# A change to a kernel

A Trainium2 kernel in Tile. Each change is traced through the code before it is run; then its result is given, and at the end why.

## The inputs

From the reference program:

~~~python
D_MODEL = 1024
BATCH = 1
SEQ = 256
DEPTH = 2
PLE_DIM = 256
N_EVEN = (DEPTH + 1) // 2
N_ODD = DEPTH // 2
D_CONV_A = D_MODEL // 2
CONV_A_WIDTH = 3
GDN_HEADS = 4
GDN_DK = D_MODEL // 8
GDN_DV = D_MODEL // 8
GDN_CONV_WIDTH = 4
GDN_CHUNK = 64
DIFF_HEADS = 4
DIFF_DH = D_MODEL // 16
DIFF_QBLK = 128
NUM_BUCKETS = 32
MAX_DISTANCE = 128
D_CONF = D_MODEL // 2
CONF_WIDTH = 31
D_FF = 11 * D_MODEL // 4
N_EXPERTS = 8
TOP_K = 2
D_FF_EXPERT = 7 * D_MODEL // 2
MOE_BLOCK = 256
EPS = 1e-6
EV_WIDTHS = (D_CONV_A, D_CONV_A, D_CONV_A,
             GDN_HEADS * GDN_DK, GDN_HEADS * GDN_DK, GDN_HEADS * GDN_DV,
             GDN_HEADS * GDN_DV, GDN_HEADS, GDN_HEADS)
EV_IN = 3 * D_CONV_A + 2 * GDN_HEADS * GDN_DK + 2 * GDN_HEADS * GDN_DV + 2 * GDN_HEADS
EV_OUT = D_CONV_A + GDN_HEADS * GDN_DV
OD_WIDTHS = (DIFF_HEADS * 2 * DIFF_DH, DIFF_HEADS * 2 * DIFF_DH, DIFF_HEADS * 2 * DIFF_DH, 2 * D_CONF)
OD_IN = 3 * DIFF_HEADS * 2 * DIFF_DH + 2 * D_CONF
~~~

The reference program's inputs, by name, type and shape:

~~~text
x: float32 [1, 256, 1024]
p: float32 [2, 1, 256, 256]
norm_mix_g: float32 [2, 1024]
norm_ffn_g: float32 [2, 1024]
norm_ple_g: float32 [2, 1024]
final_norm_g: float32 [1024]
ev_w_in: float32 [1, 1024, 3592]
ev_conv_a: float32 [1, 3, 512]
ev_gdn_conv: float32 [1, 4, 1536]
ev_gdn_A_log: float32 [1, 4]
ev_gdn_dt_bias: float32 [1, 4]
ev_gdn_norm_g: float32 [1, 128]
ev_w_out: float32 [1, 1024, 1024]
od_w_in: float32 [1, 1024, 2560]
od_lambda: float32 [1, 4, 64]
od_diff_norm_g: float32 [1, 128]
od_conf_dw_w: float32 [1, 31, 512]
od_conf_dw_b: float32 [1, 512]
od_conf_ln_g: float32 [1, 512]
od_conf_ln_b: float32 [1, 512]
od_w_out: float32 [1, 1024, 1024]
rel_bias: float32 [32, 4]
ffn_w_gate_up: float32 [1, 1024, 5632]
ffn_w_down: float32 [1, 2816, 1024]
moe_router: float32 [1, 1024, 8]
moe_w_gate_up: float32 [1, 8, 1024, 7168]
moe_w_down: float32 [1, 8, 3584, 1024]
ple_w_proj: float32 [2, 256, 1024]
ple_w_gate: float32 [2, 1024, 1024]
~~~

## The kernel

This version passes the check below. Parts that the changes do not touch are left out, as marked.

~~~python
import math
from contextlib import ExitStack
import concourse.bass as bass
import concourse.tile as tile
from concourse import mybir
from concourse._compat import with_exitstack
F32 = mybir.dt.float32
F32R = mybir.dt.float32r
I32 = mybir.dt.int32
AF = mybir.ActivationFunctionType
ALU = mybir.AluOpType
AX = mybir.AxisListType
MUL, ADD, SUB, MAX = ALU.mult, ALU.add, ALU.subtract, ALU.max
P = 128
D = 1024
T = 256
NB = 2
KT = D // P
EPS = 1e-6
DFF = 2816
DFE = 3584
NE = 8
LEVELS = (2, 4, 8, 16, 32, 64)
BL = 384
NEG = -1.0e30
LAMBDA_INIT = 0.8 - 0.6 * math.exp(-0.3)
# ... lines 27 to 33 left out
    c0 = c[:, C_L0:]
# ... lines 35 to 43 left out
    oh = np.zeros((33, BL), np.float32)
# ... lines 45 to 53 left out
_COLUMNS = [("norm_mix_g", "mix"), ("norm_ffn_g", "ffn"), ("norm_ple_g", "ple"), ("ev_conv_a", "conva"), ("ev_gdn_conv", "gconv"),
            ("od_conf_dw_w", "dw"), ("od_conf_dw_b", "cb"), ("od_conf_ln_g", "lng"), ("od_conf_ln_b", "lnb")]
_ROWS = ["ev_gdn_dt_bias", "ev_gdn_A_log", "ev_gdn_norm_g", "od_diff_norm_g", "od_lambda", "final_norm_g"]
_SMALL = [n for n, _ in _COLUMNS] + _ROWS
AT = {"mix": 0, "ffn": 16, "ple": 32, "conva": 48, "gconv": 60, "dw": 108, "cb": 232, "lng": 236, "lnb": 240}
N_COL = 244
N_ROW = (4 + 4 + 128, 128 + 256, 1024)
def pack_small(given):
    import numpy as np
    cols = np.concatenate([np.asarray(given[n]).reshape(-1, P) for n, _ in _COLUMNS], 0)
    row = np.concatenate([np.asarray(given[n]).reshape(1, -1) for n in _ROWS], 1)
    return np.ascontiguousarray(cols.T), row
# ... lines 66 to 71 left out
):
    nc = tc.nc
    pe, act, dve, pool, sync = nc.tensor, nc.scalar, nc.vector, nc.gpsimd, nc.sync
    cp = ctx.enter_context(tc.tile_pool(name="cp", bufs=1))
    wr = ctx.enter_context(tc.tile_pool(name="wr", bufs=1))
    gp = ctx.enter_context(tc.tile_pool(name="gp", bufs=1))
    ar = ctx.enter_context(tc.tile_pool(name="ar", bufs=1))
    dr = ctx.enter_context(tc.tile_pool(name="dr", bufs=1, space=bass.MemoryType.DRAM))
    ps = ctx.enter_context(tc.tile_pool(name="ps", bufs=1, space=bass.MemoryType.PSUM))
    def pa(name, shape=(P, 512)):
        return ps.tile(list(shape), F32, tag="a", name=name, bufs=4)
    def s2(name, shape, dt=F32):
        return ar.tile(list(shape), dt, tag="s2", name=name, bufs=S2_BUFS)
    def py(name, shape=(P, 512)):
        return ps.tile(list(shape), F32, tag="y", name=name, bufs=2)
    def pt(name, shape=(P, 512)):
        return ps.tile(list(shape), F32, tag="t", name=name, bufs=2)
    h = cp.tile([P, NB, D], F32, name="h")
    xv = x.rearrange("o (b p) d -> p (o b) d", p=P)
    cst = cp.tile([P, C_L0], F32, name="cst")
    prm = cp.tile([P, N_COL], F32, name="prm")
# ... lines 93 to 96 left out
    ident = cst[:, C_ID : C_ID + P]
    stU = cst[:, C_STU : C_STU + P]
    iota = cst[:, C_IO : C_IO + P]
    iota8 = cst[:, C_IO8 : C_IO8 + NE]
    ones = cp.tile([P, P], F32, name="ones")
    pool.memset(ones, 1.0)
    pool.memset(ar.tile([P, PAD], F32, name="pad"), 0.0)
    def pcol(name, i):
        at = AT[name] + i
        return prm[:, at : at + 1]
    def wsplit(raw, name):
        n, per = raw.shape[1], math.prod(raw.shape[2:])
        step = max(1, min(n, SPL_COLS // per))
        res = []
        for i in range(0, n, step):
            shape = [P, min(step, n - i)] + list(raw.shape[2:])
            wh = wr.tile(shape, F32R, tag="wh", name=f"h_{name}_{i}", bufs=SPL_BUFS)
            wl = wr.tile(shape, F32R, tag="wl", name=f"l_{name}_{i}", bufs=SPL_BUFS)
            last["wcopy"] = act.copy(wh, raw[:, i : i + step])
            last["wsplit"] = dve.tensor_tensor(wl, raw[:, i : i + step], wh.bitcast(F32), SUB)
            res += [(wh[:, j], wl[:, j]) for j in range(shape[1])]
        return res
    early, last = {}, {}
    def after(*names):
        stack = ExitStack()
        for n in names:
            stack.enter_context(tc.issue_after(last[n].ins))
        return stack
    def wraw(view, shape, name, tag=None):
        raw = early.pop(name, None)
        if raw is None:
            if tag:
                raw = gp.tile([P] + list(shape), F32, tag=tag, name=f"r_{name}", bufs=XT_BUFS)
            else:
                raw = wr.tile([P] + list(shape), F32, tag="raw", name=f"r_{name}", bufs=RAW_BUFS)
            sync.dma_start(raw, view)
        return raw
    def wload(view, shape, name, tag=None):
        return wsplit(wraw(view, shape, name, tag), name)
    def mm(o, a, b, start, stop, shared=False):
        last["mm"] = pe.matmul(o, a, b, start=start, stop=stop, skip_group_check=shared)
    def mm3(o, a, b, start, stop, shared=False):
        mm(o, a[0], b[0], start, False, shared)
        mm(o, a[0], b[1], False, False, shared)
        mm(o, a[1], b[0], False, stop, shared)
    def mm3s(triples, start, stop):
        for o, a, b in triples:
            mm(o, a[0], b[0], start, False)
        for o, a, b in triples:
            mm(o, a[1], b[0], False, False)
        for o, a, b in triples:
            mm(o, a[0], b[1], False, stop)
    def parts(shape, tag, name, pool_, bufs=1):
        return (pool_.tile(shape, F32R, tag=tag + "h", name=name + "h", bufs=bufs),
                pool_.tile(shape, F32R, tag=tag + "l", name=name + "l", bufs=bufs))
    def split(dst, src, scale=None):
        if scale is None:
            last["high"] = act.copy(dst[0], src)
            last["split"] = dve.tensor_tensor(dst[1], src, dst[0].bitcast(F32), SUB)
        else:
            last["high"] = act.activation(dst[0], src, AF.Copy, scale=scale)
            last["split"] = dve.scalar_tensor_tensor(dst[1], src, scale, dst[0].bitcast(F32), MUL, SUB)
    def sub2(pr, *idx):
        return pr[0][idx], pr[1][idx]
    uid = [0]
    def rsqrt(v, n):
        uid[0] += 1
        y = gp.tile([P, n], F32, tag=f"rq{n}", name=f"rq{uid[0]}", bufs=2)
        t = gp.tile([P, n], F32, tag=f"rt{n}", name=f"rt{uid[0]}", bufs=2)
        dve.tensor_scalar(t.bitcast(I32), v.bitcast(I32), 1, None, ALU.logical_shift_right)
        dve.tensor_scalar(y.bitcast(I32), t.bitcast(I32), -1, 0x5F3759DF, MUL, ADD)
        for _ in range(3):
            dve.scalar_tensor_tensor(t, y, -0.5, y, MUL, MUL)
            dve.tensor_tensor(t, t, v, MUL)
            last["rsqrt"] = dve.scalar_tensor_tensor(y, t, 1.5, y, ADD, MUL)
        return y
    HALF = (slice(0, 512), slice(512, 1024))
    BLOCKS = [(b, n) for b in range(NB) for n in range(2)]
    PIECES = [(b, c, 512) for c in (0, 512) for b in range(NB)]
    def sum_sq(ss, name, b, i):
        junk = s2(f"jk_{name}{b}{i}", [P, 512])
        act.activation(junk, h[:, b, HALF[i]], AF.Square, accum_out=ss[:, i : i + 1])
    def inv_root(ss, name, n):
        m = gp.tile([P, n], F32, tag=f"ms{n}", name=f"ms_{name}", bufs=2)
        ss = ss.rearrange("q (b i) -> q b i", i=2)
        dve.tensor_tensor(m, ss[:, :, 0], ss[:, :, 1], ADD)
        dve.tensor_scalar(m, m, 1.0 / D, EPS, MUL, ADD)
        return rsqrt(m, n)
    def inv_rms(name, b):
        ss = gp.tile([P, 2], F32, tag="ss", name=f"ss_{name}{b}", bufs=2)
        for i in range(2):
            sum_sq(ss, name, b, i)
        return inv_root(ss, f"{name}{b}", 1)
    def transpose_h(gname, k):
        q = (pt, py)[k // 4](f"nt_{gname}_{k}", (P, 2, T))
        for b in range(NB):
            for j in range(2):
                pe.transpose(q[:, j, b * P : (b + 1) * P], h[:, b, (k + j) * P : (k + j + 1) * P], ident)
        return q
    def gained(xT, gname, k):
        q = transpose_h(gname, k)
        for j in range(2):
            split(sub2(xT, slice(None), k + j), q[:, j, :], scale=pcol(gname[:3], 8 * int(gname[3]) + k + j))
    def late_norm_T(gname):
        xT = parts([P, KT, T], "xT", f"x_{gname}", gp, bufs=XT_BUFS)
        for k in range(0, KT, 2):
            gained(xT, gname, k)
        return xT, [inv_rms(gname, b) for b in range(NB)]
    def halves_norm_T(gname):
        xT = parts([P, KT, T], "xT", f"x_{gname}", gp, bufs=XT_BUFS)
        ss = gp.tile([P, NB * 2], F32, name=f"ss_{gname}")
        def half_done(i):
            for k in (4 * i, 4 * i + 2):
                gained(xT, gname, k)
            last[gname, i, "high"], last[gname, i, "low"] = last["high"], last["split"]
            for b in range(NB):
                sum_sq(ss[:, 2 * b : 2 * b + 2], gname, b, i)
        def roots():
            rr = inv_root(ss, gname, NB)
            return [rr[:, b : b + 1] for b in range(NB)]
        return xT, half_done, roots
    def spread(r, name):
        q = pt(f"sp_{name}", (P, T))
        for b in range(NB):
            mm(q[:, b * P : (b + 1) * P], r[b].to_broadcast([P, P]), ident, True, True)
        rB = gp.tile([P, T], F32, tag="rB", name=f"rB_{name}")
        act.copy(rB, q)
        return rB, rB[:, None, :].to_broadcast([P, 2, T])
    def tview(w, r0, nr, c0, ncol):
        return w[r0 : r0 + nr, c0 : c0 + ncol].rearrange("(k q) c -> q k c", q=P)
    def proj_T(w, c0, xT, name):
        wt = [wload(tview(w, k * P, 4 * P, c0, 512), (4, 512), f"{name}{k}") for k in (0, 4)]
        banks = [pa(f"{name}a", (P, 2, T)), pa(f"{name}b", (P, 2, T))]
        for k in range(KT):
            for c in range(4):
                mm3(banks[c // 2][:, c % 2, :], sub2(wt[k // 4][k % 4], slice(None), slice(c * P, c * P + P)), sub2(xT, slice(None), k),
                    k == 0 and c % 2 == 0, k == KT - 1, True)
        return banks
    def proj_tok(w, c0, xT, name):
        banks = [pa(f"{name}_{b}") for b in range(NB)]
        for k0 in range(0, KT, 4):
            wt = wload(tview(w, k0 * P, 4 * P, c0, 512), (4, 512), f"{name}{k0}")
            for k in range(k0, k0 + 4):
                for b in range(NB):
                    mm3(banks[b], sub2(xT, slice(None), k, slice(b * P, b * P + P)), wt[k - k0], k == 0, k == KT - 1)
        return banks
    def proj4(w, src, name, order, halves=(), pieces=PIECES, pins={}):
        banks = {(b, c): (pa if c % 512 == 0 else py)(f"{name}_{b}{c}", (P, n)) for b, c, n in pieces}
        def add(piece, k, w, c0, start, stop):
            b, c, n = piece
            mm3(banks[b, c], src(k, slice(b * P, b * P + P)), sub2(w, slice(None), slice(c - c0, c - c0 + n)), start, stop)
# ... lines 248 to 262 left out
    def of(xT):
        return lambda k, s: sub2(xT, slice(None), k, s)
    def add_proj(w, src, name, order, scale=None):
        for (b, c), q in sorted(proj4(w, src, name, order).items()):
            s = slice(c, c + 512)
            if scale is None:
                last["h"] = dve.tensor_tensor(h[:, b, s], q, h[:, b, s], ADD)
            else:
                dve.scalar_tensor_tensor(h[:, b, s], q, scale[b], h[:, b, s], MUL, ADD)
    def ple_T(i, bank, mark=""):
        pr = wraw(p[i, 0].rearrange("(b q) c -> q b c", q=P), (NB, 256), f"pr{i}{mark}")
        pT = (s2(f"pTh{i}{mark}", [P, 2, T], F32R), s2(f"pTl{i}{mark}", [P, 2, T], F32R))
        q = bank(f"pp{i}{mark}", (P, 2, T))
        for k in range(2):
            for b in range(NB):
                pe.transpose(q[:, k, b * P : (b + 1) * P], pr[:, b, k * P : (k + 1) * P], ident)
        split(pT, q)
        return pT
    def ple_proj(i, pT, mark=""):
        raw = wraw(tview(ple_w_proj[i], 0, 2 * P, 0, D), (2, D), f"pj{i}{mark}")
# ... lines 283 to 292 left out
        banks, res = {}, [[None, None] for b in range(NB)]
        def product(b, n, bank=pa):
            q = banks[b, n] = bank(f"pj{i}_{b}{n}{mark}")
            for k in range(2):
                mm3(q, sub2(pT, slice(None), k, slice(b * P, b * P + P)), wt[k, n], k == 0, k == 1)
        def copy(b, n):
            res[b][n] = s2(f"pj{i}{b}{n}{mark}", [P, 512])
            act.copy(res[b][n], banks[b, n])
        return product, copy, res
    def ple(i, o, tail=None, mark="", norm=None):
        xT, r = norm or late_norm_T(f"ple{i}{mark}")
        pieces = LAST_PIECES if tail else PIECES
        pins = {2: [(f"ple{i}", 0, "high"), (f"ple{i}", 0, "low")]} if norm else {}
        banks = proj4(ple_w_gate[i], of(xT), f"pg{i}{mark}", (0, 2), (4,), pieces, pins)
        order = pieces if tail else sorted(pieces)
        gate = {}
        def sigmoid(j):
            if j < len(order):
                b, c, n = order[j]
                gate[j] = s2(f"pg{i}{b}{c}{mark}", [P, n])
                last["sigmoid"] = act.activation(gate[j], banks[b, c], AF.Sigmoid, scale=r[b])
# ... lines 314 to 322 left out
    def layer0_mixer():
        with tc.tile_pool(name="l0", bufs=1) as lp:
            W = ev_w_in[0]
            row = lp.tile([P, N_ROW[0]], F32, name="row")
            pool.dma_start(row, row_in[0:1, 0 : N_ROW[0]].to_broadcast([P, N_ROW[0]]))
            cst0 = lp.tile([P, C_N - C_L0], F32, name="cst0")
# ... lines 329 to 332 left out
            def small(name, shape=(P, NB, 4)):
                return lp.tile(list(shape), F32, name=name)
            def pz(n, name):
                return (py, pt)[n](name, (P, 4, P))
            def col4(t):
                return t[:, :, None].to_broadcast([P, 4, P])
# ... lines 339 to 349 left out
            sg = [lp.tile([P, 512], F32, name=f"sg{b}") for b in range(NB)]
# ... lines 351 to 382 left out
            for n in range(NB):
# ... lines 384 to 394 left out
                dve.tensor_tensor(decT[n], pdt, upI[:, None, :].to_broadcast([P, 4, P]), MUL)
            def conv_silu(nm, seg):
                res = []
                for j, bank in enumerate(proj_T(W, 1536 + 512 * seg, xT, f"in_{nm}")):
# ... lines 399 to 407 left out
                return lambda hd, n: res[hd // 2][:, hd % 2, n * P : (n + 1) * P]
            def rows(src, n, name):
                q = pz(n, name)
                for hd in range(4):
                    pe.transpose(q[:, hd, :], src(hd, n), ident)
                return q
            def sums(q, dst, name):
                jk = s2(name, [P, 4, P])
                for hd in range(4):
                    act.activation(jk[:, hd, :], q[:, hd, :], AF.Square, accum_out=dst[:, hd : hd + 1])
# ... lines 418 to 420 left out
            for n in range(NB):
                q = rows(kT, n, f"pkt{n}")
                sums(q, nk[:, n], f"jkk{n}")
                krow.append(lp.tile([P, 4, P], F32, name=f"krow{n}"))
# ... lines 425 to 431 left out
            for n in range(NB):
                Ti.append(lp.tile([P, 4, P], F32, name=f"Ti{n}"))
# ... lines 434 to 436 left out
            for n in range(NB):
# ... lines 438 to 443 left out
                tt = lp.tile([P, 4, 64], F32, tag="Ym", name=f"tt{n}", bufs=2)
# ... lines 445 to 450 left out
                act.copy(U[n], pu)
            def pairs(t, b, half):
                return t.rearrange("q u (m two b) -> q (u m) two b", two=2, b=b)[:, :, half, :]
            for lv, b in enumerate(LEVELS):
                last = lv == len(LEVELS) - 1
                for n in range(NB):
# ... lines 457 to 459 left out
                    Ym = lp.tile([P, 4, 64], F32, tag="Ym", name=f"Ym{b}{n}", bufs=2)
# ... lines 461 to 551 left out
            rs = lp.tile([P, T], F32, name="rs")
# ... lines 553 to 567 left out
    def layer0_ffn():
        with tc.tile_pool(name="ffn", bufs=1) as lp:
            W = ffn_w_gate_up[0]
# ... lines 571 to 582 left out
            for c in range(nt // 2):
                wt = []
                for k in (0, 4):
                    raw = wr.tile([P, 4, 2, 256], F32, tag="raw", name=f"r_gu{c}{k}", bufs=RAW_BUFS)
# ... lines 587 to 602 left out
    def spare(name):
        return ("xTh", "xTl")[SPARE.index(name) % 2] if name in SPARE else None
    def gate_up_view(e, c, k):
        c0, n = CHUNKS[c]
        rows = moe_w_gate_up[0][e][k * P : (k + 1024 // n) * P].rearrange("q (j c) -> q j c", j=2)[:, :, c0 : c0 + n]
        return rows if n == 1024 else rows.rearrange("(t q) j c -> q t j c", q=P)
    def gate_up_shape(c):
        n = CHUNKS[c][1]
        return (2, n) if n == 1024 else (2, 2, n)
    def gate_up_raw(e, c, k):
        name = f"gu{e}_{c}_{k}"
        raw = early.pop(name, None)
# ... lines 615 to 617 left out
        if tag:
            raw = gp.tile([P, *gate_up_shape(c)], F32, tag=tag, name=f"r_{name}", bufs=XT_BUFS)
        else:
            raw = wr.tile([P, *gate_up_shape(c)], F32, tag="raw", name=f"r_{name}", bufs=RAW_BUFS)
        view = gate_up_view(e, c, k)
# ... lines 623 to 628 left out
    def layer1_mixer():
        with tc.tile_pool(name="l1", bufs=1) as lp:
            W = od_w_in[0]
# ... lines 632 to 634 left out
            tb = lp.tile([33, 4], F32, name="tb")
            dve.memset(tb[32:33, :], NEG)
            act.dma_start(tb[0:32, :], rel_bias)
            oh = lp.tile([33, BL], F32, name="oh")
            act.dma_start(oh, oh_in)
            tbp, ohr = parts([33, 4], "tb", "tb", lp), lp.tile([33, BL], F32R, name="ohr")
            split(tbp, tb)
            act.copy(ohr, oh)
            bd = dr.tile([4, P * BL + BL], F32, name="bd")
# ... lines 644 to 655 left out
            row1 = lp.tile([P, N_ROW[1]], F32, name="row1")
            pool.dma_start(row1, row_in[0:1, N_ROW[0] : N_ROW[0] + N_ROW[1]].to_broadcast([P, N_ROW[1]]))
            lv = row1[:, 128:384].rearrange("q (a two c) -> q a two c", a=2, two=2)
            lpr = lp.tile([P, 2, 64], F32, name="lpr")
            dve.tensor_tensor(lpr, lv[:, :, 0, :], lv[:, :, 1, :], MUL)
            le = lp.tile([P, 2], F32, name="le")
            dve.tensor_reduce(le, lpr, AX.X, ADD)
            act.activation(le, le, AF.Exp)
            nlam = lp.tile([P, 1], F32, name="nlam")
            dve.tensor_tensor(nlam, le[:, 1:2], le[:, 0:1], SUB)
            dve.tensor_scalar(nlam, nlam, -LAMBDA_INIT, None, ADD)
            gB = lp.tile([P, P], F32, name="gB1")
            act.mul(gB, row1[:, 0:128], 1.0 - LAMBDA_INIT)
            cg = [lp.tile([P, 2, T], F32, name=f"cg{j}") for j in range(2)]
            cc = [lp.tile([P, 2, T], F32, name=f"cc{j}") for j in range(2)]
# ... lines 671 to 676 left out
            def conformer_conv():
                banks = {}
                for c, first in enumerate(CONV_DVE):
                    for sft in range(first, 31):
                        if sft == first:
                            banks[c] = pa(f"cv{c}", (P, T))
                        if (sft - first) % 4 == 0:
                            dg = lp.tile([P, 4, P], F32, tag="dg", name=f"dg{c}{sft}", bufs=2)
# ... lines 685 to 702 left out
            sso = lp.tile([P, NB, 4], F32, name="sso1")
            for n in range(NB):
                nk = P * (n + 1)
                for hp in (0, 2):
# ... lines 707 to 715 left out
                    nmx = lp.tile([P, 2, 2], F32, tag="nmx", name=f"nmx{n}{hp}", bufs=2)
                    z = lp.tile([P, 2, 2], F32, tag="z", name=f"z{n}{hp}", bufs=2)
# ... lines 718 to 743 left out
            so = lp.tile([P, 8], F32, name="so1")
# ... lines 745 to 767 left out
            var = lp.tile([P, NB], F32, name="var")
# ... lines 769 to 786 left out
    def layer1_moe(pT):
        lp = ctx.enter_context(tc.tile_pool(name="moe", bufs=1))
        wrt = lp.tile([P, KT, NE], F32, name="wrt")
        act.dma_start(wrt, moe_router[0].rearrange("(k q) c -> q k c", q=P))
        product, copy, pj1 = ple_proj(1, pT)
        todo, made = list(BLOCKS), []
        xT = gp.tile([P, KT, T], F32, tag="xTh", name="x_ffn1", bufs=XT_BUFS)
        ss = gp.tile([P, NB * 2], F32, name="ss_ffn1")
# ... lines 795 to 801 left out
                    dve.tensor_scalar(xT[:, k + j, :], q[:, j, :], pcol("ffn", 8 + k + j), None, MUL)
# ... lines 803 to 807 left out
        def some_products(n):
            for _ in range(n):
                made.append(todo.pop(0))
                product(*made[-1])
# ... lines 812 to 816 left out
        WG, WD = moe_w_gate_up[0], moe_w_down[0]
# ... lines 818 to 825 left out
        def sm(name, shape=(P, NB, NE), dt=F32):
            return lp.tile(list(shape), dt, name=name)
        def split_h(b, i):
            split(hsp[b][i], h[:, b, HALF[i]], scale=r[b])
        def top(name, L):
            m, v, vm, o = sm(name + "m", (P, NB, 1)), sm(name + "v"), sm(name + "vm", (P, NB, 1)), sm(name + "o")
            dve.tensor_reduce(m, L, AX.X, MAX)
            dve.tensor_tensor(v, L, m.to_broadcast([P, NB, NE]), ALU.is_equal)
            dve.tensor_tensor(v, v, iota8[:, None, :].to_broadcast([P, NB, NE]), MUL)
            dve.tensor_reduce(vm, v, AX.X, MAX)
            dve.tensor_tensor(o, v, vm.to_broadcast([P, NB, NE]), ALU.is_equal)
            return m, o
        with after("r", "l0"):
            m1, o1 = top("a", pl)
        L = sm("L")
        dve.scalar_tensor_tensor(L, o1, -3.0e38, pl, MUL, ADD)
        m2, o2 = top("b", L)
        Mk = sm("Mk")
        last["Mk"] = dve.tensor_tensor(Mk, o1, o2, ADD)
# ... lines 845 to 849 left out
        mm(pr[:, 1, :], ones, Mk[:, 0, :], True, False)
        mm(pr[:, 1, :], stU, Mk[:, 1, :], False, True)
        pos = sm("pos")
        dve.scalar_tensor_tensor(pos, pr, 1.0, Mk, ADD, MUL)
        with after("mm"):
            some_products(PRODUCTS[2])
        def gather(pair):
            oh = s2(f"oh{pair}", [P, NB, 2, P], F32R)
            for b in range(NB):
                for j in range(2):
                    e = 2 * pair + j
                    last["oh"] = dve.tensor_scalar(oh[:, b, j, :], iota, pos[:, b, e : e + 1], None, ALU.is_equal)
            if pair == 0:
                with after("oh"):
                    for b in range(NB):
                        split_h(b, 1)
                last["h1"], last["l1"] = last["high"], last["split"]
            xe = parts([P, KT, T], "xT", f"xe{pair}", gp, bufs=XT_BUFS)
            for k in range(0, KT, 2):
                q = (py if pair == 0 and k >= 4 else pt)(f"xg{pair}{k}", (P, 2, T))
                for j in range(2):
                    n = 0
                    for b in range(NB):
                        for part in hsp[b][k // 4]:
                            mm(q[:, j, :], part[:, (k % 4 + j) * P : (k % 4 + j + 1) * P], oh[:, b].rearrange("q a c -> q (a c)"), n == 0, n == 3)
                            n += 1
                for j in range(2):
                    split(sub2(xe, slice(None), k + j), q[:, j, :], scale=pcol("ffn", 8 + k + j))
            q = pt(f"oq{pair}", (P, 2, NB, P))
            for j in range(2):
                for b in range(NB):
                    pe.transpose(q[:, j, b, :], oh[:, b, j, :].bitcast(F32), ident)
            ohT = s2(f"ohT{pair}", [P, 2, NB, P], F32R)
            act.copy(ohT, q)
            return xe, ohT
        first = gather(0)
        with after("mm"):
            some_products(PRODUCTS[3])
        with after("h1"):
            for bn in made:
                copy(*bn)
        cnt, G = sm("cnt", (P, 1), I32), sm("G")
        def gates():
            g1, g2, cmx = sm("g1", (P, NB, 1)), sm("g2", (P, NB, 1)), sm("cmx", (P, 1))
            dve.tensor_tensor(g2, m2, m1, SUB)
            dve.tensor_tensor(g2, g2, rr[:, :, None], MUL)
            act.activation(g2, g2, AF.Exp)
            dve.tensor_scalar(g1, g2, 1.0, None, ADD)
            dve.reciprocal(g1, g1)
            dve.tensor_tensor(g2, g2, g1, MUL)
            dve.tensor_tensor(G, o1, g1.to_broadcast([P, NB, NE]), MUL)
            dve.tensor_tensor(o2, o2, g2.to_broadcast([P, NB, NE]), MUL)
            dve.tensor_tensor(G, G, o2, ADD)
            q = pt("cnt", (P, NE))
            for b in range(NB):
                mm(q, ones, Mk[:, b, :], b == 0, b == NB - 1)
            dve.tensor_reduce(cmx, q, AX.X, MAX)
            dve.tensor_copy(cnt, cmx)
        def gate_up_weights(e, c):
            step = 1024 // CHUNKS[c][1]
            for k in range(0, KT, step):
                if (e, c, k) == (0, 0, 0):
                    wt = first_weights
                else:
                    with after("l1", "h1") if (e, c, k) == (0, 0, 1) else ExitStack():
                        wt = wsplit(gate_up_raw(e, c, k), f"{e}_{c}_{k}")
                for t in range(step):
                    for j in range(2):
                        yield k + t, j, wt[j] if step == 1 else sub2(wt[t], slice(None), j)
        def gate_up(e, c, xe, mid):
            ns = CHUNKS[c][1] // 512
            banks = [[pa(f"m{nm}{e}{c}{i}") for i in range(ns)] for nm in "gu"]
            xs = slice((e % 2) * P, (e % 2) * P + P)
            for k, j, wt in gate_up_weights(e, c):
                if (k, j) == (MID, 0):
                    mid()
                mm3s([(banks[j][i], sub2(xe, slice(None), k, xs), sub2(wt, slice(None), slice(i * 512, i * 512 + 512))) for i in range(ns)],
                     k == 0, k == KT - 1)
            def activate():
                res = []
                with after("wcopy", "wsplit"):
                    for i in range(ns):
                        sg = s2(f"msg{e}{c}{i}", [P, 512])
                        act.activation(sg, banks[0][i], AF.Silu)
                        dve.tensor_tensor(sg, banks[1][i], sg, MUL)
                        res.append(sg)
                return res
            return activate
        def h_T(e, c, sgs):
            res = []
            for i, sg in enumerate(sgs):
                q = pt(f"mt{e}{c}{i}", (P, 4, P))
                for g in range(2):
                    for k in range(2):
                        pe.transpose(q[:, 2 * g + k, :], sg[:, 256 * g + k : 256 * g + 256 : 2], ident)
                hT = (s2(f"mhh{e}{c}{i}", [P, 4, P], F32R), s2(f"mhl{e}{c}{i}", [P, 4, P], F32R))
                split(hT, q)
                res += [sub2(hT, slice(None), k) for k in range(4)]
            return res
        def down(e, c, hT, yb, between):
            c0, n = CHUNKS[c]
            res = None
            for g in range(n // 256):
                nm = f"d{e}_{c}_{g}"
                view = WD[e][c0 + g * 256 : c0 + g * 256 + 256].rearrange("(q k) c -> q k c", k=2)
                wt = wload(view, (2, D), nm, spare(nm))
                for i in range(2):
                    mm3s([(yb[half], hT[2 * g + i], sub2(wt[i], slice(None), HALF[half])) for half in range(2)],
                         c == g == i == 0, c == len(CHUNKS) - 1 and g == n // 256 - 1 and i == 1)
                if g == n // 512 - 1 and between:
                    res = between()
            return res
        def combine(e, yb, ohT, half):
            s = slice(half * 512, half * 512 + 512)
            yp = (s2(f"yh{e}{half}", [P, 512], F32R), s2(f"yl{e}{half}", [P, 512], F32R))
            split(yp, yb[half])
            for b in range(NB):
                q = pt(f"cb{e}{half}{b}")
                mm(q, ohT[:, e % 2, b, :], yp[0], True, False)
                mm(q, ohT[:, e % 2, b, :], yp[1], False, True)
                dve.scalar_tensor_tensor(h[:, b, s], q, G[:, b, e : e + 1], h[:, b, s], MUL, ADD)
        yb, xe, hT = {}, {0: first}, {}
        def back(e, c, between=None):
            if c == 0:
                yb[e] = [py(f"y{e}{half}") for half in range(2)]
            if (e, c) == (NE - 1, len(CHUNKS) - 1):
                part = hT.pop((e, c))
                rows = WD[e][CHUNKS[c][0] :].rearrange("(g q k) c -> g q k c", k=2, q=P)
                for half in range(2):
                    raw = wr.tile([P, 4, 512], F32, tag="raw", name=f"r_dl{half}", bufs=RAW_BUFS)
                    for g in range(2):
                        sync.dma_start(raw[:, 2 * g : 2 * g + 2], rows[g][:, :, HALF[half]])
                    wt = wsplit(raw, f"dl{half}")
                    for k in range(4):
                        mm3(yb[e][half], part[k], wt[k], False, k == 3)
                    combine(e, yb[e], xe[e // 2][1], half)
                    last_norm[1](half)
                return
            res = down(e, c, hT.pop((e, c)), yb[e], between)
            if c == len(CHUNKS) - 1:
                for half in range(2):
                    combine(e, yb[e], xe[e // 2][1], half)
            return res
        def more_slots(e, pos):
            oh, ohT = s2(f"voh{e}", [P, NB, P]), s2(f"vot{e}", [P, NB, P])
            for b in range(NB):
                dve.tensor_scalar(oh[:, b, :], iota, pos[:, b, e : e + 1], None, ALU.is_equal)
            xe = gp.tile([P, KT, P], F32, tag="xTl", name=f"vx{e}", bufs=XT_BUFS)
            for k in range(KT):
                q = pt(f"vg{e}{k}")
                n = 0
                for b in range(NB):
                    for part in hsp[b][k // 4]:
                        mm(q[:, :P], part[:, k % 4 * P : (k % 4 + 1) * P].bitcast(F32), oh[:, b], n == 0, n == 3)
                        n += 1
                act.activation(xe[:, k, :], q[:, :P], AF.Copy, scale=pcol("ffn", 8 + k))
            q = pt(f"vq{e}", (P, NB, P))
            for b in range(NB):
                pe.transpose(q[:, b, :], oh[:, b, :], ident)
            act.copy(ohT, q)
            yb = [py(f"vy{e}{half}") for half in range(2)]
            for c in range(7):
                banks = pa(f"vgb{e}{c}"), pa(f"vub{e}{c}")
                for k in range(0, KT, 2):
                    w = gp.tile([P, 2, 2, 512], F32, tag="xTh", name=f"vw{e}{c}{k}", bufs=XT_BUFS)
                    for j in range(2):
                        sync.dma_start(w[:, :, j, :], tview(WG[e], k * P, 2 * P, j * DFE + c * 512, 512))
                    for i in range(2):
                        for j in range(2):
                            mm(banks[j], xe[:, k + i, :], w[:, i, j, :], k + i == 0, k + i == KT - 1)
                sg = s2(f"vs{e}{c}", [P, 512])
                act.activation(sg, banks[0], AF.Silu)
                dve.tensor_tensor(sg, banks[1], sg, MUL)
                q = pt(f"vt{e}{c}", (P, 4, P))
                for i in range(4):
                    pe.transpose(q[:, i, :], sg[:, i * P : (i + 1) * P], ident)
                hT = s2(f"vh{e}{c}", [P, 4, P])
                act.copy(hT, q)
                for k in range(0, 4, 2):
                    w = gp.tile([P, 2, D], F32, tag="xTh", name=f"vd{e}{c}{k}", bufs=XT_BUFS)
                    sync.dma_start(w, tview(WD[e], c * 512 + k * P, 2 * P, 0, D))
                    for i in range(2):
                        for half in range(2):
                            mm(yb[half], hT[:, k + i, :], w[:, i, half * 512 : half * 512 + 512], c == 0 and k + i == 0, c == 6 and k + i == 3)
            for half in range(2):
                s = slice(half * 512, half * 512 + 512)
                y = s2(f"vy{e}{half}", [P, 512])
                act.copy(y, yb[half])
                for b in range(NB):
                    q = pt(f"vc{e}{half}{b}")
                    mm(q, ohT[:, b, :], y, True, True)
                    dve.scalar_tensor_tensor(h[:, b, s], q, G[:, b, e : e + 1], h[:, b, s], MUL, ADD)
        def overflow():
            over = nc.values_load(cnt[0:1, 0:1], min_val=0, max_val=T)
            def more():
                pos2 = lp.tile([P, NB, NE], F32, name="pos2")
                dve.tensor_scalar(pos2, pos, -float(P), None, ADD)
                for e in range(NE):
                    more_slots(e, pos2)
            return over > P, more
        prev = None
        for e in range(NE):
            for c in range(len(CHUNKS)):
                if e % 2 == 1 and c == 2 and e < NE - 1:
                    xe[e // 2 + 1] = gather(e // 2 + 1)
                def mid():
                    if prev:
                        hT[prev] = h_T(*prev, sg)
                    if (e, c) == (0, LATE):
                        for bn in todo:
                            product(*bn, pt)
                            copy(*bn)
                activate = gate_up(e, c, xe[e // 2][0], mid)
                if prev:
                    sg = back(*prev, activate)
                else:
                    sg = activate()
# ... lines 1067 to 1072 left out
        return pj1, (last_norm[0], last_norm[2]()), overflow
    def finish(src):
        ov = out.rearrange("o (b p) d -> p (o b) d", p=P)
        for b in range(NB):
            sync.dma_start(ov[:, b, :], src[:, b, :])
# ... lines 1078 to 1099 left out
    def last_part(pj, mark="", norm=None):
        fin = gp.tile([P, 4 * len(LAST_PIECES)], F32, tag="fin", name=f"fin{mark}")
# ... lines 1102 to 1132 left out
    over, more = overflow()
    with tc.If(over):
        more()
        product, copy, pj1 = ple_proj(1, ple_T(1, pt, "v"), "v")
# ... lines 1137 to 1140 left out
LAST_PIECES = ((0, 0, 512), (0, 512, 512), (1, 0, 512), (1, 512, 256), (1, 768, 256))
RAW_BUFS = 11
PAD = 8
CONV_DVE = (31, 31, 5, 9)
MID = 1
X_DVE = (3, 7)
PRODUCTS = (0, 2, 1, 0)
LATE = 1
CHUNKS = ((0, 1024), (1024, 1024), (2048, 1024), (3072, 512))
SPARE = ("gu0_0_0", "gu0_0_1", "d0_0_1", "d0_0_3", "d0_1_1", "d0_1_3", "d0_2_1", "d0_2_3", "d0_3_1", "d1_0_1", "d1_0_3")
S2_BUFS = 12
SPL_BUFS = 4
SPL_COLS = 1024
XT_BUFS = 2
_INS = ['x', 'p', 'ev_w_in', 'ev_w_out', 'od_w_in', 'od_w_out', 'rel_bias', 'ffn_w_gate_up', 'ffn_w_down', 'moe_router',
        'moe_w_gate_up', 'moe_w_down', 'ple_w_proj', 'ple_w_gate']
_OUTS = [((1, 256, 1024), 'float32')]
def kernel(**inputs):
# ... lines 1159 to 1168 left out
    for name, a in given.items():
        arrays[f"in_{name}_dram"] = a
        args.append(nc.dram_tensor(f"in_{name}_dram", a.shape, _mybir.dt.from_np(a.dtype), kind="ExternalInput").ap())
    for i, (shape, dtype) in enumerate(_OUTS):
        dt = _mybir.dt.from_np(_np.dtype(dtype))
        args.append(nc.dram_tensor(f"out_{i}_dram", shape, dt, kind="ExternalOutput").ap())
# ... lines 1175 to 1180 left out
~~~

## The check

Each version is built for the chip and then run in the instruction-level simulator with its race detector on. The run must end, and the outputs must be finite and agree with the reference within bounds. A version can fail by a data race, a semaphore race, a deadlock, NaN or inf, wrong values, a read of memory that it has not written, or a refusal by the build. The simulator fills memory that was never written with NaN and refuses most reads of bytes that still belong to an earlier tile. Tile gives a tile its slot at its first write; tiles of one tag take their slots in the order in which the code first writes them, while other ready work may be reordered; a deadlock over slots is found when the kernel is built.

## Change 1, to the kernel above

~~~diff
--- before.py
+++ after.py
@@ -602,9 +602,17 @@
             return pj0
     def spare(name):
         return ("xTh", "xTl")[SPARE.index(name) % 2] if name in SPARE else None
+    ids = {}
+    def expert(w, e):
+        if e == 0:
+            return w[0][0]
+        if e not in regs:
+            regs[e] = nc.values_load(ids["t"][0:1, e - 1 : e], engines=[mybir.EngineType.SP], min_val=1, max_val=NE - 1)
+        return w[0][bass.ds(regs[e], 1)].rearrange("o r c -> (o r) c")
+    regs = {}
     def gate_up_view(e, c, k):
         c0, n = CHUNKS[c]
-        rows = moe_w_gate_up[0][e][k * P : (k + 1024 // n) * P].rearrange("q (j c) -> q j c", j=2)[:, :, c0 : c0 + n]
+        rows = expert(moe_w_gate_up, e)[k * P : (k + 1024 // n) * P].rearrange("q (j c) -> q j c", j=2)[:, :, c0 : c0 + n]
         return rows if n == 1024 else rows.rearrange("(t q) j c -> q t j c", q=P)
     def gate_up_shape(c):
         n = CHUNKS[c][1]
@@ -851,20 +859,46 @@
         mm(pr[:, 1, :], stU, Mk[:, 1, :], False, True)
         pos = sm("pos")
         dve.scalar_tensor_tensor(pos, pr, 1.0, Mk, ADD, MUL)
+        NO = NE - 1
+        pn = pt("cnt", (P, NE))
+        for b in range(NB):
+            mm(pn, ones, Mk[:, b, :], b == 0, b == NB - 1)
         with after("mm"):
             some_products(PRODUCTS[2])
+        key, cmp, rank, Pm = sm("key", (P, NE)), sm("cmp", (P, NO, NO)), sm("rank", (P, NO)), sm("Pm", (P, NO, NO))
+        tmp, posr = sm("tmp", (P, NB, NO, NO)), sm("posr")
+        dve.scalar_tensor_tensor(key, pn, float(NE), iota8, MUL, ADD)
+        dve.tensor_tensor(cmp, key[:, None, 1:].to_broadcast([P, NO, NO]), key[:, 1:, None].to_broadcast([P, NO, NO]), ALU.is_ge)
+        dve.tensor_reduce(rank, cmp, AX.X, ADD)
+        dve.tensor_tensor(Pm, rank[:, None, :].to_broadcast([P, NO, NO]), iota[:, :NO, None].to_broadcast([P, NO, NO]), ALU.is_equal)
+        def ranked(dst, src):
+            for b in range(NB):
+                dve.tensor_tensor(tmp[:, b], src[:, b, None, 1:].to_broadcast([P, NO, NO]), Pm, MUL)
+            dve.tensor_reduce(dst[:, :, 1:], tmp, AX.X, ADD)
+            dve.tensor_copy(dst[:, :, 0:1], src[:, :, 0:1])
+        ranked(posr, pos)
+        def order():
+            idf, ids["t"] = sm("idf", (P, NO)), sm("ids", (P, NO), I32)
+            dve.tensor_tensor(cmp, Pm, iota8[:, None, 1:].to_broadcast([P, NO, NO]), MUL)
+            dve.tensor_reduce(idf, cmp, AX.X, ADD)
+            dve.tensor_scalar(idf, idf, -1.0, float(NE), MUL, ADD)
+            dve.tensor_copy(ids["t"], idf)
+        def few(e):
+            return e >= FEW
         def gather(pair):
-            oh = s2(f"oh{pair}", [P, NB, 2, P], F32R)
+            small = few(2 * pair)
+            n_e, n_s = (4, P // 2) if small else (2, P)
+            oh = s2(f"oh{pair}", [P, NB, n_e, n_s], F32R)
             for b in range(NB):
-                for j in range(2):
+                for j in range(n_e):
                     e = 2 * pair + j
-                    last["oh"] = dve.tensor_scalar(oh[:, b, j, :], iota, pos[:, b, e : e + 1], None, ALU.is_equal)
+                    last["oh"] = dve.tensor_scalar(oh[:, b, j, :], iota[:, :n_s], posr[:, b, e : e + 1], None, ALU.is_equal)
             if pair == 0:
                 with after("oh"):
                     for b in range(NB):
                         split_h(b, 1)
                 last["h1"], last["l1"] = last["high"], last["split"]
-            xe = parts([P, KT, T], "xT", f"xe{pair}", gp, bufs=XT_BUFS)
+            xe = parts([P, KT // 2, n_e, 2, n_s] if small else [P, KT, T], "xT", f"xe{pair}", gp, bufs=XT_BUFS)
             for k in range(0, KT, 2):
                 q = (py if pair == 0 and k >= 4 else pt)(f"xg{pair}{k}", (P, 2, T))
                 for j in range(2):
@@ -874,21 +908,42 @@
                             mm(q[:, j, :], part[:, (k % 4 + j) * P : (k % 4 + j + 1) * P], oh[:, b].rearrange("q a c -> q (a c)"), n == 0, n == 3)
                             n += 1
                 for j in range(2):
-                    split(sub2(xe, slice(None), k + j), q[:, j, :], scale=pcol("ffn", 8 + k + j))
-            q = pt(f"oq{pair}", (P, 2, NB, P))
-            for j in range(2):
-                for b in range(NB):
-                    pe.transpose(q[:, j, b, :], oh[:, b, j, :].bitcast(F32), ident)
-            ohT = s2(f"ohT{pair}", [P, 2, NB, P], F32R)
-            act.copy(ohT, q)
-            return xe, ohT
-        first = gather(0)
+                    dst, src = sub2(xe, slice(None), k + j) if not small else None, q[:, j, :]
+                    if small:
+                        x4 = xe[(k + j) // 4][:, (k + j) % 4]
+                        dst, src = (x4[:, :, 0], x4[:, :, 1]), src.rearrange("q (e s) -> q e s", e=n_e)
+                    split(dst, src, scale=pcol("ffn", 8 + k + j))
+            ohT = []
+            for j0 in range(0, n_e, 2):
+                one = oh.bitcast(F32)[:, :, j0 : j0 + 2]
+                if small:
+                    twice = s2(f"ot{pair}{j0}", [P, NB, 2, 2, n_s])
+                    for b in range(NB):
+                        act.copy(twice[:, b], one[:, b, :, None, :].to_broadcast([P, 2, 2, n_s]))
+                    one = twice.rearrange("q b e i s -> q b e (i s)")
+                q = pt(f"oq{pair}{j0}", (P, 2, NB, P))
+                for j in range(2):
+                    for b in range(NB):
+                        pe.transpose(q[:, j, b, :], one[:, b, j, :], ident)
+                t = s2(f"ohT{pair}{j0}", [P, 2, NB, P], F32R)
+                act.copy(t, q)
+                ohT += [t[:, 0], t[:, 1]]
+            for j in range(n_e):
+                slots[2 * pair + j] = ohT[j]
+                s = slice(j * n_s, j * n_s + n_s)
+                if small:
+                    tokens[2 * pair + j] = [xe[k // 4][:, k % 4, j].rearrange("q i s -> q (i s)") for k in range(KT)]
+                else:
+                    tokens[2 * pair + j] = [sub2(xe, slice(None), k, s) for k in range(KT)]
+        slots, tokens = {}, {}
+        gather(0)
+        order()
         with after("mm"):
             some_products(PRODUCTS[3])
         with after("h1"):
             for bn in made:
                 copy(*bn)
-        cnt, G = sm("cnt", (P, 1), I32), sm("G")
+        cnt, G, Gr, cap = sm("cnt", (P, 1), I32), sm("G"), sm("Gr"), sm("cap", (P, NE))
         def gates():
             g1, g2, cmx = sm("g1", (P, NB, 1)), sm("g2", (P, NB, 1)), sm("cmx", (P, 1))
             dve.tensor_tensor(g2, m2, m1, SUB)
@@ -900,10 +955,12 @@
             dve.tensor_tensor(G, o1, g1.to_broadcast([P, NB, NE]), MUL)
             dve.tensor_tensor(o2, o2, g2.to_broadcast([P, NB, NE]), MUL)
             dve.tensor_tensor(G, G, o2, ADD)
-            q = pt("cnt", (P, NE))
-            for b in range(NB):
-                mm(q, ones, Mk[:, b, :], b == 0, b == NB - 1)
-            dve.tensor_reduce(cmx, q, AX.X, MAX)
+            ranked(Gr, G)
+            dve.tensor_scalar(cap[:, 1:], rank, FEW - 0.5, P / 2.0, ALU.is_gt, MUL)
+            dve.memset(cap[:, 0:1], 0.0)
+            dve.tensor_tensor(key, key, iota8, SUB)
+            dve.scalar_tensor_tensor(key, key, 1.0 / NE, cap, MUL, ADD)
+            dve.tensor_reduce(cmx, key, AX.X, MAX)
             dve.tensor_copy(cnt, cmx)
         def gate_up_weights(e, c):
             step = 1024 // CHUNKS[c][1]
@@ -916,19 +973,29 @@
                 for t in range(step):
                     for j in range(2):
                         yield k + t, j, wt[j] if step == 1 else sub2(wt[t], slice(None), j)
-        def gate_up(e, c, xe, mid):
+        def products(e, triples, start, stop):
+            if not few(e):
+                return mm3s(triples, start, stop)
+            for part in range(2):
+                for o, a, b in triples:
+                    mm(o, a, b[part], start and part == 0, stop and part == 1)
+        def gate_up(e, c, mid):
             ns = CHUNKS[c][1] // 512
             banks = [[pa(f"m{nm}{e}{c}{i}") for i in range(ns)] for nm in "gu"]
-            xs = slice((e % 2) * P, (e % 2) * P + P)
             for k, j, wt in gate_up_weights(e, c):
                 if (k, j) == (MID, 0):
                     mid()
-                mm3s([(banks[j][i], sub2(xe, slice(None), k, xs), sub2(wt, slice(None), slice(i * 512, i * 512 + 512))) for i in range(ns)],
-                     k == 0, k == KT - 1)
+                products(e, [(banks[j][i], tokens[e][k], sub2(wt, slice(None), slice(i * 512, i * 512 + 512))) for i in range(ns)],
+                         k == 0, k == KT - 1)
             def activate():
                 res = []
                 with after("wcopy", "wsplit"):
                     for i in range(ns):
+                        if few(e):
+                            res.append([s2(f"ms{nm}{e}{c}{i}", [P, 512]) for nm in "gu"])
+                            for j in range(2):
+                                act.copy(res[i][j], banks[j][i])
+                            continue
                         sg = s2(f"msg{e}{c}{i}", [P, 512])
                         act.activation(sg, banks[0][i], AF.Silu)
                         dve.tensor_tensor(sg, banks[1][i], sg, MUL)
@@ -938,6 +1005,19 @@
         def h_T(e, c, sgs):
             res = []
             for i, sg in enumerate(sgs):
+                if few(e):
+                    q = pt(f"mt{e}{c}{i}", (P, 2, 4, P // 2))
+                    for j in range(2):
+                        for g in range(2):
+                            for k in range(2):
+                                mm(q[:, j, 2 * g + k, :], sg[j][:, 256 * g + k : 256 * g + 256 : 2], both, True, True)
+                    t = s2(f"mgu{e}{c}{i}", [P, 4, P // 2])
+                    act.activation(t, q[:, 0], AF.Silu)
+                    dve.tensor_tensor(t, q[:, 1], t, MUL)
+                    hT = s2(f"mh{e}{c}{i}", [P, 4, 2, P // 2], F32R)
+                    split((hT[:, :, 0], hT[:, :, 1]), t)
+                    res += [hT[:, k].rearrange("q i s -> q (i s)") for k in range(4)]
+                    continue
                 q = pt(f"mt{e}{c}{i}", (P, 4, P))
                 for g in range(2):
                     for k in range(2):
@@ -951,44 +1031,46 @@
             res = None
             for g in range(n // 256):
                 nm = f"d{e}_{c}_{g}"
-                view = WD[e][c0 + g * 256 : c0 + g * 256 + 256].rearrange("(q k) c -> q k c", k=2)
+                view = expert(moe_w_down, e)[c0 + g * 256 : c0 + g * 256 + 256].rearrange("(q k) c -> q k c", k=2)
                 wt = wload(view, (2, D), nm, spare(nm))
                 for i in range(2):
-                    mm3s([(yb[half], hT[2 * g + i], sub2(wt[i], slice(None), HALF[half])) for half in range(2)],
-                         c == g == i == 0, c == len(CHUNKS) - 1 and g == n // 256 - 1 and i == 1)
+                    products(e, [(yb[half], hT[2 * g + i], sub2(wt[i], slice(None), HALF[half])) for half in range(2)],
+                             c == g == i == 0, c == len(CHUNKS) - 1 and g == n // 256 - 1 and i == 1)
                 if g == n // 512 - 1 and between:
                     res = between()
             return res
-        def combine(e, yb, ohT, half):
+        def combine(e, yb, half):
             s = slice(half * 512, half * 512 + 512)
             yp = (s2(f"yh{e}{half}", [P, 512], F32R), s2(f"yl{e}{half}", [P, 512], F32R))
             split(yp, yb[half])
             for b in range(NB):
                 q = pt(f"cb{e}{half}{b}")
-                mm(q, ohT[:, e % 2, b, :], yp[0], True, False)
-                mm(q, ohT[:, e % 2, b, :], yp[1], False, True)
-                dve.scalar_tensor_tensor(h[:, b, s], q, G[:, b, e : e + 1], h[:, b, s], MUL, ADD)
-        yb, xe, hT = {}, {0: first}, {}
+                mm(q, slots[e][:, b, :], yp[0], True, False)
+                mm(q, slots[e][:, b, :], yp[1], False, True)
+                dve.scalar_tensor_tensor(h[:, b, s], q, Gr[:, b, e : e + 1], h[:, b, s], MUL, ADD)
+        yb, hT = {}, {}
+        both = sm("both", (P, P // 2))
+        dve.tensor_tensor(both, ident[:, : P // 2], ident[:, P // 2 :], ADD)
         def back(e, c, between=None):
             if c == 0:
                 yb[e] = [py(f"y{e}{half}") for half in range(2)]
             if (e, c) == (NE - 1, len(CHUNKS) - 1):
                 part = hT.pop((e, c))
-                rows = WD[e][CHUNKS[c][0] :].rearrange("(g q k) c -> g q k c", k=2, q=P)
+                rows = expert(moe_w_down, e)[CHUNKS[c][0] :].rearrange("(g q k) c -> g q k c", k=2, q=P)
                 for half in range(2):
                     raw = wr.tile([P, 4, 512], F32, tag="raw", name=f"r_dl{half}", bufs=RAW_BUFS)
                     for g in range(2):
                         sync.dma_start(raw[:, 2 * g : 2 * g + 2], rows[g][:, :, HALF[half]])
                     wt = wsplit(raw, f"dl{half}")
                     for k in range(4):
-                        mm3(yb[e][half], part[k], wt[k], False, k == 3)
-                    combine(e, yb[e], xe[e // 2][1], half)
+                        products(e, [(yb[e][half], part[k], wt[k])], False, k == 3)
+                    combine(e, yb[e], half)
                     last_norm[1](half)
                 return
             res = down(e, c, hT.pop((e, c)), yb[e], between)
             if c == len(CHUNKS) - 1:
                 for half in range(2):
-                    combine(e, yb[e], xe[e // 2][1], half)
+                    combine(e, yb[e], half)
             return res
         def more_slots(e, pos):
             oh, ohT = s2(f"voh{e}", [P, NB, P]), s2(f"vot{e}", [P, NB, P])
@@ -1040,18 +1122,18 @@
                     mm(q, ohT[:, b, :], y, True, True)
                     dve.scalar_tensor_tensor(h[:, b, s], q, G[:, b, e : e + 1], h[:, b, s], MUL, ADD)
         def overflow():
-            over = nc.values_load(cnt[0:1, 0:1], min_val=0, max_val=T)
+            over = nc.values_load(cnt[0:1, 0:1], min_val=0, max_val=T + P // 2)
             def more():
                 pos2 = lp.tile([P, NB, NE], F32, name="pos2")
-                dve.tensor_scalar(pos2, pos, -float(P), None, ADD)
+                dve.scalar_tensor_tensor(pos2, pos, -float(P), cap[:, None, :].to_broadcast([P, NB, NE]), ADD, ADD)
                 for e in range(NE):
                     more_slots(e, pos2)
             return over > P, more
         prev = None
         for e in range(NE):
             for c in range(len(CHUNKS)):
-                if e % 2 == 1 and c == 2 and e < NE - 1:
-                    xe[e // 2 + 1] = gather(e // 2 + 1)
+                if e % 2 == 1 and c == 2 and e <= FEW - 1:
+                    gather(e // 2 + 1)
                 def mid():
                     if prev:
                         hT[prev] = h_T(*prev, sg)
@@ -1059,7 +1141,7 @@
                         for bn in todo:
                             product(*bn, pt)
                             copy(*bn)
-                activate = gate_up(e, c, xe[e // 2][0], mid)
+                activate = gate_up(e, c, mid)
                 if prev:
                     sg = back(*prev, activate)
                 else:
@@ -1143,6 +1225,7 @@
 PAD = 8
 CONV_DVE = (31, 31, 5, 9)
 MID = 1
+FEW = 4
 X_DVE = (3, 7)
 PRODUCTS = (0, 2, 1, 0)
 LATE = 1
~~~

### Trace

1. The diff, hunk by hunk.
   - `expert`, `ids`, `regs`: an SP register per expert rank from an int32 SBUF tile; DRAM weight views become dynamic for e ≥ 1.
   - After `pos`: `pn` (PSUM tag "t"), small `moe` tiles `key`, `cmp`, `rank`, `Pm`, `tmp`, `posr`; `order` fills `ids`.
   - `gather`: for pair 2, four experts of 64 slots. Tag "s2" takes `oh`, two `twice`, two `ohT`; xT tags take `[P, 4, 4, 2, 64]`.
   - `gates`: `Gr`, `cap`; counts from `key`.
   - `products`, `gate_up`, `activate`, `h_T`: for e ≥ 4, raw gate and up copies in "s2", transposed by matmul with `both`.
   - `down`, `combine`, `back`: use `slots[e]`, `Gr`.
   - `overflow`: `cap` added to `pos2`. Loop: gathers at e = 1 and 3 only. `FEW = 4`. `S2_BUFS = 12` is untouched.

2. Does the ranking give a permutation? `key` = 8·count + `iota8`. `idf` is turned by `-1.0, float(NE)`, so the code takes `iota8[e] = 8 - e`; its construction is left out, but with those distinct values keys never tie. `rank[i]` counts keys j ≥ key i, so ranks are 1..7. `Pm` compares with `iota[:, :NO]`, which starts at 1, as `pos = (pr + 1) * Mk` requires. Row r of `Pm` therefore has a single one, and `ids` lies in 1..7, inside the load's bounds.

3. Who writes `ids["t"]` before SP loads it? `order()` stands after `gather(0)`, and `expert` with e ≥ 1 is first called from `gate_up_raw(1, 0, 0)`, later in the code. The e = 0 views skip the register. Part of `gate_up_raw` is left out, so the queue of its DMA is not seen; the printed expert weight loads use `sync`, the engine the register lives on.

4. Do the few-expert shapes hold? `xe[(k+j)//4][:, (k+j)%4]` is [P, 4, 2, 64]; each half holds 4·512 = 2048 floats, equal to the old KT·T. A token operand is [P, 128]: 64 high columns, then 64 low. Multiplying by wh, then wl, yields high and low rows. `both[p, s]` is one where p mod 64 = s, so the matmul in `h_T` adds both rows. Its eight outputs of 64 columns fill one 2 KiB bank, each start and stop in one matmul. The Trainium skill's PSUM page says a start clears the bank's bits and not its data, and nothing accumulates here, so earlier columns survive. `twice` duplicates the one-hot, so `combine` sums both rows too. Values are right.

5. Overflow arithmetic: `cap` is 64 for rank > 3.5, indexed by expert. `pos2` is pos − 64 or pos − 128. A rank-4 count is at most 512/4 = 128, so 128 further slots suffice, and `max_val = 320` covers count + cap. This path is sound.

6. Space: the new `moe` tiles come to about 1.4 KB per partition with rounding. The total cannot be formed, because the tiles of `hsp` and the layer pools are partly left out; growth is small.

7. Do the 12 slots of tag "s2" suffice at `gather(2)`? Long-lived tiles there: four `pj1` copies (`made` gives three, the LATE trip the fourth, all returned in `pj1` for the final part) and one `ohT` of pair 1. With (3,1)'s two `msg` tiles that is 7. Adding `oh`, `ot20`, `ohT20`, `ot22`, `ohT22` gives 12 even if nothing is freed. It fits. Afterwards the base is 4 + 1 + 2 = 7, where the earlier code had 4 + 1 + 1 = 6.

8. Trip (3,2): base 7, `sg` 2, first hT pair 2, giving 11. The first `sg` is freed, the second hT pair brings 12, then 11. `activate` stands after g = 1, by when the first hT pair is dead: 7 + 2 + 2 = 11. It fits.

9. Trip (4,0): `back(3, 3, activate)` runs `down(3, 3)`. Here n = 512, so `between` runs after g = 0 with `mhh`/`mhl` still read by g = 1. The base is 7, plus 2, plus four `ms` tiles from `res.append([s2(f"ms{nm}{e}{c}{i}", [P, 512]) for nm in "gu"])`, which makes 13. Does the fourth copy lock up? The g = 1 matmuls need `d3_3_1` weights and y banks, none of which wait on that copy. They finish, the hT pair is freed, and the fourth copy proceeds. That point only delays.

10. Next in the same trip comes `combine(3, yb[3], 0)`. Held in "s2": four `pj1`, `ohT` of pair 1 (read by this very combine through `slots[3]`, up to half 1), `ohT20` and `ohT22` (needed by experts 4 to 7), and four `ms` tiles of (4,0). That is 11. `split(yp, yb[half])` writes `yh30` into slot 12 and then needs a thirteenth for `yl30`.

11. What could free a slot for `yl30`?
   - `pj1`: read after the MoE only.
   - Pair 2's `ohT` tiles: read by `combine(4..7)`.
   - Pair 1's `ohT`: its last read is in `combine(3, ..., 1)`, whose `yh31`, `yl31` come after `yl30` in tag "s2".
   - The `ms` tiles: read only by `h_T(4, 0)`, inside `gate_up(4, 1)`. Could those matmuls run early? They write `pt("mt400")`, tag "t", and that tag's first writes follow code order: `cb300`, `cb301`, `cb310`, `cb311`, then `mt400`. The first matmul of `cb310` reads `yh31`, which follows `yl30`.

   Every route returns to `yl30`.

12. Would reordering across engines open it? Other ready work may move, yet both tags keep first-write order: `yl30` before `yh31` in "s2", and `cb310` before `mt400` in "t". The four `ms` tiles precede `yh30` because `activate` is called within `down`, before `combine`. The cycle stands on any schedule: `yl30` waits for an `ms` release, that waits for `mt400`, that for `cb310`, that for `yh31`, that for `yl30`.

13. Cross-check of the count at other boundaries. Expert 1 to 2: 4 + 1 + 1 + 2 `msg` = 8, plus 2 for yp. Expert 4 to 5: 4 + 2 + 4 = 10, plus 2 = 12, an exact fit. Only 3 to 4 holds both the old pair's `ohT` and two new ones beside four `ms` tiles.

14. Weighing: ranking, layouts, registers and overflow trace clean, with no race found. The slot cycle in tag "s2" is certain from the printed lines and is met while building, before any value is computed. The forecast is a deadlock reported by the build.

Verdict before the run: it deadlocks (chance of passing: 7 in 100).

### Result

The version deadlocked.

~~~text
DeadlockException: Deadlock detected!
Tile yl30_10123 (needed by I-10125, InstTensorTensor from kernel.py::155) is waiting for a slot of tag 's2' of pool 'ar' (bufs=12); all of that tag's slots are held by msg400_10092, msg401_10096, msu400_10093, msu401_10097, ohT10_7199, ohT20_9396, ohT22_9406, pj100_5562, pj101_5564, pj110_5566, pj111_5831, yh30_10122.
Tile h_d4_0_2_0_10372 (needed by I-10374, InstTensorCopy from kernel.py::115) is waiting for a slot of tag 'wh' of pool 'wr' (bufs=4); all of that tag's slots are held by h_d4_0_0_0_10328, h_d4_0_0_1_10332, h_d4_0_1_0_10346, h_d4_0_1_1_10350.
Tile r_d4_1_1_10602 (needed by I-10603, InstDMACopy from kernel.py::132) is waiting for a slot of tag 'raw' of pool 'wr' (bufs=11); all of that tag's slots are held by r_d4_0_2_10370, r_d4_0_3_10388, r_d4_1_0_10584, r_gu4_2_0_10410, r_gu4_2_1_10428, r_gu4_2_2_10476, r_gu4_2_3_10494, r_gu4_2_4_10512, r_gu4_2_5_10530, r_gu4_2_6_10548, r_gu4_2_7_10566.
If the tiles on a line above must be live at the same time, raise bufs= for their tag or give some of them another tag.
  line 1258, in kernel: with _tile.TileContext(nc) as tc:
~~~

## Trying a fix

Steps 10 to 12 found this fault. `yl30` waits for tag "s2" (bufs=12), held by `yh30`, `pj100` to `pj111`, `ohT10`, `ohT20`, `ohT22` and the four `msg40`/`msu40` tiles. The lines on 'wh' and 'raw' name later tiles, starved behind it. `combine` must need no such slot.

~~~diff
--- before.py
+++ after.py
@@ -1042,5 +1042,6 @@
         def combine(e, yb, half):
             s = slice(half * 512, half * 512 + 512)
-            yp = (s2(f"yh{e}{half}", [P, 512], F32R), s2(f"yl{e}{half}", [P, 512], F32R))
+            yp = (wr.tile([P, 512], F32R, tag="wh", name=f"yh{e}{half}", bufs=SPL_BUFS),
+                  wr.tile([P, 512], F32R, tag="wl", name=f"yl{e}{half}", bufs=SPL_BUFS))
             split(yp, yb[half])
             for b in range(NB):
~~~

The output halves now rotate through "wh" and "wl", whose earlier tiles serve matmuls earlier in the code, so `combine(3)` finishes and frees `ohT10`. Tag "s2" then has a base of 6; with four `ms` tiles, `mgu400` and `mh400` it needs at most 12, even if nothing is freed, and later trips stay within that. No slot is added and 2 KB fits a 4 KB one. The risk is a fault beyond the old deadlock, in values or in unprinted tail lines. Chance of passing: 79 in 100.

The patched version passed the check.

The run confirms that the build finds slots and that the check passes; the patched version was not run on a chip. It cures the fault. "`combine` must need no such slot" is too strong: with `yl` alone moved, `yh30` is the twelfth holder and fits. In exchange, the weight splits now share the slots of "wh" and "wl" with `combine`.

## Why change 1 failed

The rule is Tile's: tiles of one tag get their slots at first write, in code order, so a tile deadlocks when every release it could use needs, directly or through the order of another tag, a first write that cannot come before its own. Before the change, (4,0) held two activation tiles and one `ohT` for pair 2. With the `pj1` copies, pair 1's `ohT` and the output halves, that made 4 + 1 + 1 + 2 + 2 = 10 of 12 slots. After it, pair 2 holds two `ohT` tiles and (4,0) four activation tiles, so the same point needs 4 + 1 + 2 + 4 + 2 = 13.

On a chip. The build stops while the instructions are being ordered, so no program exists and nothing reaches a chip.

The trace in hindsight. The forecast was right. Steps 10 to 12 decided it, and they hold. Recounted, the 12 at `gather(2)`, the 13 at step 9 and the 10 and 12 of step 13 hold as well. Step 9's doubt about the fourth copy is settled: all four copies had slots. Step 2 rested on the left-out construction of `iota8`, and step 3 on the partly left-out `gate_up_raw`; the build stopped too early to test either in this version, but the patched version keeps those lines and passed. No second fault showed.

To carry over. When a change adds tiles to a shared tag or keeps them live longer, count its live slots at each hand-over where old and new holders overlap. Where the count exceeds the slots, follow each release that could serve the waiting tile: the build deadlocks if every one of them depends on that tile's own first write, be it through the same tag or through another.
